# A change to a kernel

A Trainium2 kernel in Tile for eight cores. Each change is traced through the code before it is run; then its result is given, and at the end why.

## The inputs

From the reference program:

~~~python
D_MODEL = 1024
BATCH = 1
SEQ = 512
DEPTH = 1
N_HEADS = 8
HEAD_DIM = 64
ATTN_WIDTH = N_HEADS * HEAD_DIM
IDX_HEADS = 4
IDX_DIM = 64
TOPK_MAX = 256
Q_BLOCK = 128
POOL_WINDOWS = (2, 4, 8, 16)
POOL_GROUPS = 4
POOL_GROUP_DIM = 128
POOL_WIDTH = POOL_GROUPS * POOL_GROUP_DIM
D_FF = 2816
CONV_WIDTH = 3
EPS = 1e-6
N_MOD = 6
IN_SIZES = (ATTN_WIDTH, ATTN_WIDTH, ATTN_WIDTH,
            IDX_HEADS * IDX_DIM, IDX_DIM, IDX_HEADS,
            POOL_WIDTH,
            D_MODEL, D_MODEL)
IN_TOTAL = sum(IN_SIZES)
kernel_name = "hybrid_dsa_pool_convffn_block"
_drawn_inputs = setup_float32
def setup_float32(seed: int = 0) -> dict:
    key = jax.random.key(0)
    ks = jax.random.split(key, 20)
    f = jnp.float32
    D = D_MODEL
    nrm = lambda k, shape, fan: jax.random.normal(k, shape, f) * (fan ** -0.5)
    return {
        "x": jax.random.normal(ks[0], (BATCH, SEQ, D), f),
        "c": jax.random.normal(ks[1], (BATCH, D), f),
        "w_ada": nrm(ks[2], (DEPTH, D, N_MOD * D), D) * 0.5,
        "b_ada": jax.random.normal(ks[3], (DEPTH, N_MOD * D), f) * 0.02,
        "norm1_g": 1.0 + 0.05 * jax.random.normal(ks[4], (DEPTH, D), f),
        "w_in": nrm(ks[5], (DEPTH, D, IN_TOTAL), D),
        "q_norm_g": 1.0 + 0.05 * jax.random.normal(ks[6], (DEPTH, HEAD_DIM), f),
        "k_norm_g": 1.0 + 0.05 * jax.random.normal(ks[7], (DEPTH, HEAD_DIM), f),
        "w_attn_br": nrm(ks[8], (DEPTH, ATTN_WIDTH, D), ATTN_WIDTH),
        "w_pool_grp": nrm(ks[9], (DEPTH, POOL_GROUPS, POOL_GROUP_DIM, POOL_GROUP_DIM), POOL_GROUP_DIM),
        "pool_scale": 1.0 + 0.1 * jax.random.normal(ks[10], (DEPTH, POOL_WIDTH), f),
        "w_pool_br": nrm(ks[11], (DEPTH, POOL_WIDTH, D), POOL_WIDTH),
        "w_out": nrm(ks[12], (DEPTH, D, D), D),
        "norm2_g": 1.0 + 0.05 * jax.random.normal(ks[13], (DEPTH, D), f),
        "w_up": nrm(ks[14], (DEPTH, D, 2 * D_FF), D),
        "conv_w": nrm(ks[15], (DEPTH, CONV_WIDTH, 2 * D_FF), CONV_WIDTH),
        "conv_b": jax.random.normal(ks[16], (DEPTH, 2 * D_FF), f) * 0.02,
        "w_down": nrm(ks[17], (DEPTH, D_FF, D), D_FF),
    }
def setup_float32(seed=0):
    import zlib
    import numpy as np
    out = dict(_drawn_inputs(seed))
    spreads = {}
    factors = {'norm1_g': 3.005,
     'q_norm_g': 8.0,
     'k_norm_g': 8.0,
     'pool_scale': 3.569,
     'norm2_g': 3.736,
     'conv_b': 8.0}
    for name, (base, spread) in spreads.items():
        noise = np.random.default_rng([zlib.crc32(name.encode()), seed]).standard_normal(out[name].shape)
        drawn = base * np.exp(spread * noise) if base else spread * noise
        out[name] = __import__('jax').numpy.asarray(drawn.astype(out[name].dtype))
    for name, factor in factors.items():
        out[name] = (out[name] * factor).astype(out[name].dtype)
    return out
def setup_inputs():
    return {k: jnp.asarray(v).astype(jnp.bfloat16) for k, v in setup_float32(0).items()}
~~~

## The kernel

This version passes the check below. Parts that the changes do not touch are left out, as marked.

~~~python
import ml_dtypes
import numpy as np
import concourse.bass as bass
import concourse.tile as tile
from concourse import mybir
BF = mybir.dt.bfloat16
F32 = mybir.dt.float32
I16 = mybir.dt.int16
I32 = mybir.dt.int32
A = mybir.AluOpType
AF = mybir.ActivationFunctionType
X = mybir.AxisListType.X
# ... lines 13 to 28 left out
def _constants():
    eye = np.eye(128, dtype=np.float32)
    p = np.arange(128)
    ident = np.concatenate([eye, eye[:, :64] + eye[:, 64:]], 1)
# ... lines 33 to 63 left out
    causal = np.zeros((8, 64, 1024), np.float32)
# ... lines 65 to 78 left out
def kernel(tc: tile.TileContext, ins: dict, outs: list) -> None:
    nc = tc.nc
    V, S, T, P = nc.vector, nc.scalar, nc.tensor, nc.gpsimd
    out = outs[0]
    base_d, band_d, causal_d, aug_d, i2f_d, search_d, sel_d = [
        nc.inline_tensor(a, name=n) for a, n in zip(_constants(), ("cbase", "cband", "ccausal", "caug", "ci2f", "csearch", "csel"))
    ]
    with tc.sbuf_pool(name="sb", bufs=1) as sb, tc.psum_pool(name="ps", bufs=1) as pp, tc.manual_schedule():
        def sbt(shape, dt, name, tag=None):
            return sb.tile(shape, dt, name=name, tag=tag or name)
        def bank(i, name, shape=(128, 512), dt=F32):
            return pp.tile(list(shape), dt, name=name, tag=f"bank{i}")
        def load(dst, src):
            nc.sync.dma_start(out=dst, in_=src)
# ... lines 93 to 98 left out
        load(ct[:], ins["c"].rearrange("o p -> p o"))
        wa = sbt([128, 6144], BF, "wa")
        wad = ins["w_ada"][0]
        load(wa[:, 0:2048], wad[:, 0:2048])
        xo = sbt([64, 1024], BF, "xo")
        S.dma_start(out=xo[:], in_=ins["x"][0])
        cb = sbt([128, 256], BF, "cb")
        load(cb[:], base_d[:, :])
        ident, i2, negi = cb[:, 0:128], cb[:, 128:192], cb[:, 192:256]
# ... lines 108 to 110 left out
        S.dma_start(out=veca[0:8, :], in_=rows("norm1_g"))
        S.dma_start(out=veca[8:56, :], in_=rows("b_ada"))
        w_in = ins["w_in"][0].rearrange("(k p) n -> p k n", p=128)
        widx = sbt([128, 8, 324], BF, "widx")
# ... lines 115 to 123 stand in the diff
        kT = sbt([66, 512], BF, "kT")
        band = sbt([128, 272], BF, "band")
        csr = sbt([128, 768], BF, "csr")
        i2b, cntz, takz, later = csr[:, 0:128], csr[0:64, 128:192], csr[0:64, 192:256], csr[:, 256:768]
        csl = sbt([128, 32], F32, "csl")
        wg = sbt([128, 8, 256], BF, "wg")
        vecb = sbt([12, 128], BF, "vecb")
        cvv = sbt([8, 352], BF, "cvv")
# ... lines 132 to 137 left out
        w_down = ins["w_down"][0].rearrange("(r q) n -> q r n", r=8)
        wd = [sbt([128, 8, 1024], BF, f"wd{j}") for j in range(2)]
        def gate(dst):
            P.memset(dst, 0.0)
# ... lines 142 to 147 stand in the diff
            load(gqk[:, 1:2], ins["k_norm_g"].rearrange("o p -> p o"))
            aug = aug_d[bass.ds(pid, 1), :, :].rearrange("o p f -> (o p) f")
            load(qT[64:66, :], aug[:, 0:512])
            load(kT[64:66, :], aug[:, 512:1024])
            load(band[:], band_d[bass.ds(pid, 1), :, :].rearrange("o p f -> (o p) f"))
        def load_branches():
            load(vecb[0:8, :], rows("norm2_g"))
            load(vecb[8:12, :], rows("pool_scale"))
            load(cvv[0:2, :], ins["conv_b"].rearrange("o (h n) -> (o h) n", h=2)[:, bass.ds(pid * 352, 352)])
            cwd = ins["conv_w"][0].rearrange("j (h n) -> j h n", h=2)
            for j in range(3):
                load(cvv[2 + 2 * j : 4 + 2 * j, :], cwd[j, :, bass.ds(pid * 352, 352)])
            for i, off in enumerate((2372, 3396)):
                load(wg[:, :, 128 * i : 128 * i + 128], w_in[:, :, bass.ds(pid * 128 + off, 128)])
            load(wgrp[:], ins["w_pool_grp"][0].rearrange("g c d -> c g d"))
            load(wpb[:], ins["w_pool_br"][0].rearrange("(g d) n -> d g n", d=128))
            load(wa[:, 2048:6144], wad[:, 2048:6144])
            for h in range(2):
                load(wbr[64 * h : 64 * h + 64, :, :], ins["w_attn_br"][0].rearrange("(r d) n -> d r n", d=64))
            for h in range(2):
                load(xh[64 * h : 64 * h + 64, :], ins["x"][0, :, 512 * h : 512 * h + 512])
# ... lines 169 to 171 left out
        def load_down(j, parts):
            n = 128 if j < 2 else 96
            for c in parts:
                load(wd[j][0:n, 2 * c : 2 * c + 2, :], w_down[128 * j : 128 * j + n, 2 * c : 2 * c + 2, :])
        mg1 = sbt([128, 8, 16], F32, "mg1")
        mg2 = sbt([128, 8, 32], F32, "mg2")
# ... lines 178 to 188 left out
        with tc.collective(replica_groups=G, shared_outs=[t[:] for t in shared], sems=17) as cc:
            sems = list(cc.sems)
            warm_count = [0]
            def warm(b, n):
                warm_count[0] += 1
                t = bank(b, f"warm{warm_count[0]}")
                for _ in range(n):
                    T.matmul(t[:], lhsT=zero[:, 0:128], rhs=zero[:], start=True, stop=True)
            def send(dst, src, pattern="R p f -> S p R f"):
                s = sems.pop(0)
                return dst, s, cc.remote_dma_broadcast_einops(dst, src, remote_sem=s, repeat=pattern)
            def send_all(dst, src):
                s = sems.pop(0)
                return dst, s, cc.remote_dma_broadcast_einops(dst, src, remote_sem=s, rearrange="R p S f -> S p R f")
            def recv(handle):
                dst, s, inc = handle
                cc.wait_inc(s, inc, acquire=[dst])
            warm(7, 8)
            sc32 = sbt([128, 1], F32, "sc32")
            S.activation(sc32[:], ct[:], AF.Silu)
            scp = sbt([128, 2], BF, "scp")
            V.tensor_copy(scp[:, 0:1], sc32[:])
            V.tensor_tensor(out=scp[:, 1:2], in0=sc32[:], in1=scp[:, 0:1], op=A.subtract)
            def mod_partials(ps, first, n):
                for t in range(n):
                    for h in range(2):
                        T.matmul(
# ... lines 216 to 225 stand in the diff
            qb = sbt([128, 2, 2, 128], BF, "qb")
            P.memset(qb[:], 0.0)
            junk = sbt([128, 1024], BF, "junk")
            ss = sbt([64, 1], F32, "ss")
# ... lines 230 to 233 left out
            V.tensor_scalar(out=ms[:], in0=ss[:], scalar1=1.0 / 1024, scalar2=EPS, op0=A.mult, op1=A.add)
# ... lines 235 to 238 left out
            for i, step in enumerate(STEPS):
                P.tensor_scalar(out=i2w[:, i, :], in0=i2f[:], scalar1=step, scalar2=0.0, op0=A.mult, op1=A.add)
            dg = sbt([64, 2, 64], BF, "dg")
            V.tensor_scalar(out=dg[:, 0, :], in0=ident[0:64, 0:64], scalar1=rstd[:], scalar2=None, op0=A.mult)
            V.scalar_tensor_tensor(
                out=dg[:, 1, :], in0=ident[0:64, 0:64], scalar=rstd[:], in1=dg[:, 0, :], op0=A.mult, op1=A.subtract
            )
            psv = bank(2, "psv", (128, 56), BF)
# ... lines 247 to 257 stand in the diff
                        stop=h == 1,
                    )
            warm(7, 6)
            mod1 = sbt([128, 16], F32, "mod1")
            V.tensor_reduce(out=mod1[:], in_=mg1[:].rearrange("p r t -> p t r"), op=A.add, axis=X)
            V.tensor_tensor(out=mod1[:], in0=mod1[:], in1=vt[:, 8:24], op=A.add)
            a1 = sbt([128, 8], F32, "a1")
            V.scalar_tensor_tensor(
                out=a1[:], in0=mod1[:, 8:16], scalar=1.0, in1=vt[:, 0:8], op0=A.add, op1=A.mult
            )
# ... lines 268 to 287 stand in the diff
            psk = bank(2, "psk", (128, 64))
            psi = [bank(b, f"psi{m}", (128, 64)) for m, b in enumerate((0, 4))]
            psw = bank(3, "psw", (128, 4))
            def index_keys(which):
                for n in which:
                    src, k = parts[n]
                    for g in range(2):
                        T.matmul(
                            psk[64 * g : 64 * g + 64, :], lhsT=widx[:, k, 256:320], rhs=rows_of(src, k),
                            start=n == 0, stop=n == 15,
                        )
            def index_queries(which):
                for m in range(2):
                    for n in which:
                        src, k = parts[n]
                        T.matmul(
                            psi[m][:], lhsT=widx[:, k, 128 * m : 128 * m + 128], rhs=rows_of(src, k),
                            start=n == 0, stop=n == 15,
                        )
                for n in which:
                    src, k = parts[n]
                    for g in range(2):
                        T.matmul(
# ... lines 311 to 319 stand in the diff
            V.tensor_tensor(out=kp[:, 1, :], in0=psk[:], in1=kp[:, 0, :], op=A.subtract)
            x_ki = send(kiT[:].rearrange("p r h t -> p r (h t)"), kp[:].rearrange("p h t -> p (h t)"))
            x_h = [
                send(hT[:, 4 * i : 4 * i + 4, :, :], hhi[i][:].rearrange("p (k t) -> p k t", k=4), "R p k t -> S p k R t")
                for i in range(2)
            ]
            warm(7, 8)
            for g in range(2):
                rs = slice(64 * g, 64 * g + 64)
                for m in range(2):
                    S.copy(qb[rs, 0, m, rs], psi[m][rs, :])
                    V.tensor_tensor(out=qb[rs, 1, m, rs], in0=psi[m][rs, :], in1=qb[rs, 0, m, rs], op=A.subtract)
            wp = sbt([128, 2], F32, "wp")
# ... lines 333 to 353 stand in the diff
            qk = sbt([128, 4, 128], BF, "qk")
            def project(i, half):
                if i % 2 == 0 and half == 0:
                    psq[i // 2] = bank((0, 1)[i // 2], f"psq{i // 2}")
                p, o = psq[i // 2], 256 * (i % 2)
                for k in range(4 * half, 4 * half + 4):
                    T.matmul(
                        p[:, o : o + 256], lhsT=hT[:, k, 2 * i : 2 * i + 2, :].rearrange("p r t -> p (r t)"),
                        rhs=wq[:, k, :], start=k == 0, stop=k == 7,
                    )
            def squares(i):
                p, o = psq[i // 2], 256 * (i % 2)
                for j in range(2):
                    S.activation(
                        junk[:, 0:64], p[:, o + 64 * j : o + 64 * j + 64], AF.Square, accum_out=ssq[:, i, j : j + 1]
                    )
            def values(j):
                S.copy(
                    vu[:, 2 * j : 2 * j + 2, :], psq[j][:].rearrange("p (i c) -> p i c", i=2)[:, :, 128:256]
                )
            rq = sbt([128, 8], F32, "rq")
            rq2 = sbt([128, 8], F32, "rq2")
            def root():
# ... lines 377 to 383 left out
            def pool():
# ... lines 385 to 395 left out
                S.copy(plo[:], psp[:])
                x_pool.append(send(pooled[:], plo[:]))
            gq32 = sbt([64, 2], F32, "gq32")
            S.activation(gq32[:, 0:1], gqk[:, 0:1], AF.Copy, scale=0.125)
            S.copy(gq32[:, 1:2], gqk[:, 1:2])
            pst = []
            def scale(i):
                for j in range(2):
                    o = 256 * (i % 2) + 64 * j
                    S.activation(
                        qk[:, i, 64 * j : 64 * j + 64], psq[i // 2][:, o : o + 64], AF.Copy,
                        scale=rq2[:, 2 * i + j : 2 * i + j + 1],
                    )
            def turn(i):
                if not pst:
                    pst.append(bank(3, "pst", (64, 2, 512), BF))
                for j in range(2):
                    T.transpose(pst[0][:, j, 128 * i : 128 * i + 128], qk[:, i, 64 * j : 64 * j + 64], ident)
            def heads(j):
                S.activation((qT, kT)[j][0:64, :], pst[0][:, j, :], AF.Copy, scale=gq32[:, j : j + 1])
# ... lines 416 to 425 stand in the diff
                for j in range(3):
                    n = 128 if j < 2 else 96
                    S.copy(vt3[0:n, j, :], psv3[0:n, j, :])
            tg = sbt([128, 2, 512], F32, "tg")
            psg = {}
            def gates(j, half):
                if half == 0:
                    psg[j] = bank(7, f"psg{j}")
                for k in range(4 * half, 4 * half + 4):
                    T.matmul(
                        psg[j][:], lhsT=wg[:, k, 128 * j : 128 * j + 128], rhs=hT[:, k, :, :],
                        start=k == 0, stop=k == 7,
                    )
                if half:
                    S.activation(tg[:, j, :], psg[j][:], AF.Tanh, scale=0.5)
            wgT = sbt([128, 4, 128], BF, "wgT")
            wps = sbt([128, 4, 128], BF, "wps")
            def groups():
                psgt = bank(5, "psgt", (128, 4, 128), BF)
                for g in range(4):
                    T.transpose(psgt[:, g, :], wgrp[:, g, :], ident)
                S.copy(wgT[:], psgt[:])
                for g in range(4):
                    P.tensor_scalar(
                        out=wps[:, g, :], in0=wpb[:, g, :], scalar1=vt2[:, 8 + g : 9 + g], scalar2=0.0,
                        op0=A.mult, op1=A.add,
                    )
            weff = sbt([64, 8, 128], BF, "weff")
            def pool_weights(b):
                pse = bank(5, f"pse{b}", (64, 4, 128))
                for r in range(4):
                    g, h = (4 * b + r) // 2, r % 2
                    T.matmul(
                        pse[:, r, :], lhsT=wgT[:, g, 64 * h : 64 * h + 64], rhs=wps[:, g, :], start=True, stop=True
                    )
                S.copy(weff[:, 4 * b : 4 * b + 4, :], pse[:])
            psm2 = []
            mp2 = sbt([128, 32], F32, "mp2")
            def rest_of_mod(q):
                if not psm2:
                    psm2.append(bank(4, "psm2", (128, 32)))
# ... lines 467 to 492 stand in the diff
            V.tensor_copy(kb[:], bound[:].bitcast(I16))
            p1 = sbt([128, 1], F32, "p1")
            V.tensor_scalar(out=p1[:], in0=kb[:], scalar1=2.0, scalar2=7.0 - SPAN, op0=A.mult, op1=A.add)
            p2 = sbt([128, 4], F32, "p2")
            V.tensor_scalar(out=p2[:], in0=csl[:, 4:8], scalar1=kb[:], scalar2=None, op0=A.subtract)
            flip = sbt([128, 512], I16, "flip", tag="mg")
            key = sbt([128, 512], I16, "key", tag="h2")
            V.tensor_scalar(
                out=flip[:], in0=sbf[:].bitcast(I16), scalar1=0.0, scalar2=32767.0, op0=A.is_lt, op1=A.mult
# ... lines 502 to 504 left out
            V.tensor_scalar(out=e0[:], in0=sg[:], scalar1=-256.0, scalar2=None, op0=A.is_ge)
            T.matmul(pn[:, 1:2], lhsT=i2b, rhs=e0[:], start=True, stop=True)
# ... lines 507 to 509 left out
            V.tensor_scalar(out=ep[:], in0=pn[:, 1:2], scalar1=1.5, scalar2=p1[:], op0=A.is_ge, op1=A.mult)
            V.tensor_scalar(out=t4[0][:], in0=p2[:], scalar1=ep[:], scalar2=None, op0=A.add)
            nz = sbt([64, 2], F32, "nz")
            rz = sbt([64, 1], F32, "rz")
# ... lines 514 to 516 left out
            work1 = sbt([64, 512], F32, "work1", tag="r1")
            psz, psr = [], []
            def zeros1():
                psz.append(bank(4, "psz", (128, 4, 64), BF))
                for j in range(4):
                    T.transpose(psz[0][:, j, :], z[:, 128 * j : 128 * j + 128], ident[0:64, 0:64])
                S.copy(zT[:], psz[0][:])
            def zeros2():
                psr.append(bank(5, "psr", (64, 512)))
                for j in range(4):
                    T.matmul(
                        psr[0][:, 128 * j : 512], lhsT=zT[:, j, :], rhs=later[:, 0 : 512 - 128 * j],
                        start=j == 0, stop=False,
                    )
                T.matmul(psr[0][:], lhsT=cntz, rhs=z[:], start=False, stop=True)
            def zeros3():
                S.activation(zs[:], psr[0][:], AF.Sign, bias=rz[:], scale=-1.0)
# ... lines 534 to 543 stand in the diff
                ind = sbt([128, 3], BF, f"ind{i}")
                S.activation(ja[:], key[:], AF.Sign, bias=t4[i][:, 2:3], scale=-1.0, accum_out=acc[:, 2:3])
                for c in range(2):
                    V.tensor_scalar(
# ... lines 548 to 567 stand in the diff
                for c in range(3):
# ... lines 569 to 585 stand in the diff
            )
            above = sbt([64, 512], BF, "above", tag="finb")
            ch = sbt([64, 1], F32, "ch")
            V.tensor_scalar(
                out=above[:], in0=key[0:64, :], scalar1=hi[:], scalar2=None, op0=A.is_gt, op1=A.add, accum_out=ch[:]
            )
            work = sbt([64, 512], F32, "work")
            V.scalar_tensor_tensor(
                out=work[:], in0=above[:], scalar=TAKEN, in1=work1[:], op0=A.mult, op1=A.add
            )
            more = sbt([64, 4], F32, "more")
            V.tensor_scalar(
                out=more[:, 0:1], in0=ch[:], scalar1=128.0, scalar2=nz[:, 1:2], op0=A.subtract, op1=A.mult
# ... lines 599 to 601 left out
            V.max(m8[:], work[:])
            V.tensor_scalar(
                out=sent[:], in0=csl[0:64, 24:32], scalar1=more[:, 0:1], scalar2=HUGE, op0=A.is_ge, op1=A.mult
            )
            V.tensor_scalar(out=more[:, 1:2], in0=more[:, 0:1], scalar1=0.0, scalar2=8.0, op0=A.max, op1=A.min)
            V.tensor_tensor(out=more[:, 2:3], in0=more[:, 0:1], in1=more[:, 1:2], op=A.not_equal)
            V.tensor_tensor(out=m8[:], in0=m8[:], in1=sent[:], op=A.add)
            V.match_replace(work[:], m8[:], work[:], TAKEN)
            T.matmul(pn[0:1, 6:7], lhsT=more[:, 2:3], rhs=csl[0:64, 3:4], start=True, stop=True)
# ... lines 611 to 635 stand in the diff
                T.matmul(pssc[i][:, 0:w], lhsT=qT[:, 128 * i : 128 * i + 128], rhs=kT[:, 0:w], start=True, stop=False)
# ... lines 637 to 643 stand in the diff
                for h in range(2):
                    T.matmul(
                        pssc[i][64 * h : 64 * h + 64, 0:w], lhsT=negi[0:64, :], rhs=mk[:, 2 * i + h, 0:w],
                        start=False, stop=True,
                    )
            recv(x_pool[0])
            psyp = bank(2, "psyp")
            def pool_branch(half):
                for r in range(4 * half, 4 * half + 4):
                    T.matmul(psyp[:], lhsT=weff[:, r, :], rhs=pooled[:, r, :], start=r == 0, stop=r == 7)
# ... lines 654 to 660 left out
            pso = bank(4, "pso", (128, 256))
# ... lines 662 to 687 left out
            def send_o(h):
                rs = slice(64 * h, 64 * h + 64)
                V.tensor_copy(ob[rs, :], pso[rs, :])
                return send(oall[rs], ob[rs, :])
# ... lines 692 to 696 left out
            S.copy(pT[:, 3, :, :], pspt[3][:])
# ... lines 698 to 703 left out
            S.copy(pT[:, 1, 0:2, :], pspt[1][:, 0:2, :])
            x_o = [send_o(1)]
            flip_p(0)
            V.tensor_copy(pT[:, 0, 0, :], pspt[0][:, 0, :])
            attend(1)
# ... lines 709 to 714 stand in the diff
            recv(x_mg2)
            mod2 = sbt([128, 32], F32, "mod2")
            V.tensor_reduce(out=mod2[:], in_=mg2[:].rearrange("p r t -> p t r"), op=A.add, axis=X)
            V.tensor_tensor(out=mod2[:], in0=mod2[:], in1=vt[:, 24:56], op=A.add)
            b2 = mod2[:, 8:16]
            a2 = sbt([128, 8], F32, "a2")
            V.scalar_tensor_tensor(
                out=a2[:], in0=mod2[:, 16:24], scalar=1.0, in1=vt2[:, 0:8], op0=A.add, op1=A.mult
            )
            gb = sbt([128, 2, 8], BF, "gb")
            S.activation(gb[:, 0, :], mod2[:, 0:8], AF.Copy, scale=0.5)
            S.copy(gb[:, 1, :], mod2[:, 24:32])
            grow = sbt([128, 2, 512], F32, "grow")
            def gate_rows(j):
                psgr = bank((3, 7)[j], f"psgr{j}")
                for h in range(2):
                    for k in range(4):
                        T.matmul(
                            psgr[64 * h : 64 * h + 64, 128 * k : 128 * k + 128],
                            lhsT=gb[:, j, 4 * h + k : 4 * h + k + 1].to_broadcast([128, 64]),
                            rhs=ident, start=True, stop=True,
                        )
# ... lines 737 to 745 stand in the diff
                for r in range(8):
                    T.matmul(
                        psy[:], lhsT=wbr[64 * h : 64 * h + 64, r, :], rhs=oall[64 * h : 64 * h + 64, r, :],
                        start=r == 0, stop=r == 7,
                    )
                cs = slice(256 * h, 256 * h + 256)
                V.scalar_tensor_tensor(
                    out=mt[:, cs], in0=tg[:, 0, cs], scalar=1.0, in1=psy[:], op0=A.add, op1=A.mult
# ... lines 754 to 760 stand in the diff
            pso2 = bank(0, "pso2")
            for k in range(8):
                for h in range(2):
                    T.matmul(
# ... lines 765 to 767 left out
            warm(6, 6)
            x1 = sbt([128, 512], F32, "x1")
            x1b = sbt([128, 512], BF, "x1b")
            xg = sbt([128, 512], F32, "xg", tag="s0")
            ss2 = sbt([128, 2], F32, "ss2")
            for c in range(2):
                cs = slice(256 * c, 256 * c + 256)
                V.tensor_tensor(out=xg[:, cs], in0=grow[:, 0, cs], in1=pso2[:, cs], op=A.mult)
                V.tensor_tensor(out=x1b[:, cs], in0=xg[:, cs], in1=xh[:, cs], op=A.add)
                S.activation(junk[:, cs], x1b[:, cs], AF.Square, accum_out=ss2[:, c : c + 1])
            pss2 = bank(1, "pss2", (128, 1))
            for c in range(2):
                T.matmul(pss2[:], lhsT=i2f[:], rhs=ss2[:, c : c + 1], start=c == 0, stop=c == 1)
            ms2 = sbt([128, 1], F32, "ms2")
            V.tensor_scalar(out=ms2[:], in0=pss2[:], scalar1=1.0 / 1024, scalar2=EPS, op0=A.mult, op1=A.add)
            rstd2 = sbt([128, 1], F32, "rstd2")
            P.tensor_tensor(out=rstd2[:], in0=ms2[:], in1=mhalf[:, 0:1], op=A.pow)
            warm(6, 4)
            dg2 = sbt([128, 64], BF, "dg2")
            V.tensor_scalar(out=dg2[:], in0=i2, scalar1=rstd2[:], scalar2=None, op0=A.mult)
            h2 = sbt([128, 8, 64], BF, "h2")
            x_h2 = []
            for h in range(2):
                psh = bank((2, 3)[h], f"psh{h}", (128, 4, 64))
                for k in range(4):
                    T.matmul(
# ... lines 794 to 811 stand in the diff
            wd.append(sbt([128, 8, 1024], BF, "wd2", tag="wout"))
            gate(wd[2][0:1, 0, 0:1])
            load_down(2, range(4))
            P.tensor_tensor(out=x1[:], in0=xg[:], in1=xh[:], op=A.add)
            warm(2, 10)
            psu = {}
            order = [(j, h) for j in range(3) for h in range(2)]
            for b, jh in zip((0, 4, 5, 6, 7, 1), order):
                psu[jh] = bank(b, f"psu{jh[0]}{jh[1]}")
            def up(jh, half, tokens=slice(0, 512)):
                j, h = jh
                n = 128 if j < 2 else 96
                c0 = 352 * h + 128 * j
                for k in range(4):
                    kk = 4 * half + k
                    T.matmul(
                        psu[jh][0:n, tokens], lhsT=wup[:, kk, c0 : c0 + n],
                        rhs=h2T[half][:, tokens.start // 64 : tokens.stop // 64, 64 * k : 64 * k + 64],
                        start=kk == 0, stop=kk == 7,
                    )
            act = sbt([128, 3, 512], BF, "act", tag="wg")
            cva = sbt([128, 6, 512], F32, "cva", tag="wa")
            saa = sbt([128, 2, 512], F32, "saa", tag="pexp")
            x_a = {}
            def conv(j):
# ... lines 837 to 853 stand in the diff
            psd = bank(2, "psd")
            def down(j):
                n = 128 if j < 2 else 96
                for r in range(8):
                    for h in range(2):
                        T.matmul(
                            psd[64 * h : 64 * h + 64, :], lhsT=actA[j][0:n, r, :],
                            rhs=wd[j][0:n, r, 512 * h : 512 * h + 512],
# ... lines 862 to 869 stand in the diff
                down(j)
            fin = sbt([128, 512], F32, "fin", tag="r1")
            finb = sbt([128, 2, 256], BF, "finb")
            x_f = []
            for c in range(2):
                cs = slice(256 * c, 256 * c + 256)
                V.tensor_tensor(out=fin[:, cs], in0=grow[:, 1, cs], in1=psd[:, cs], op=A.mult)
                V.tensor_tensor(out=finb[:, c, :], in0=fin[:, cs], in1=x1[:, cs], op=A.add)
                x_f.append(send(fall[c][:], finb[:, c, :]))
# ... lines 879 to 883 left out
~~~

## The check

Each version is built for the chip and then run in the instruction-level simulator with its race detector on. The run must end, and the outputs must be finite and agree with the reference within bounds. A version can fail by a data race, a semaphore race, a deadlock, NaN or inf, wrong values, a read of memory that it has not written, or a refusal by the build. The simulator fills memory that was never written with NaN and refuses most reads of bytes that still belong to an earlier tile. Tile gives a tile its slot at its first write; tiles of one tag take their slots in the order in which the code first writes them, while other ready work may be reordered; a deadlock over slots is found when the kernel is built.

## Change 1, to the kernel above

~~~diff
--- before.py
+++ after.py
@@ -115,9 +115,7 @@
         load(widx[:], w_in[:, :, 1536:1860])
         pid = nc.sync.partition_id()
         causal = sbt([64, 1024], BF, "causal")
-        load(causal[:], causal_d[bass.ds(pid, 1), :, :].rearrange("o p f -> (o p) f"))
         i2f = sbt([128, 128], F32, "i2f")
-        load(i2f[:], i2f_d[:, :])
         wq = sbt([128, 8, 256], BF, "wq")
         gqk = sbt([64, 2], BF, "gqk")
         qT = sbt([66, 512], BF, "qT")
@@ -142,6 +140,8 @@
         def load_heads():
             for i, off in enumerate((0, 512, 1024, 1860)):
                 load(wq[:, :, 64 * i : 64 * i + 64], w_in[:, :, bass.ds(pid * 64 + off, 64)])
+            load(causal[:], causal_d[bass.ds(pid, 1), :, :].rearrange("o p f -> (o p) f"))
+            load(i2f[:], i2f_d[:, :])
             load(csr[:], search_d[:, :])
             load(csl[:], sel_d[bass.ds(pid, 1), :, :].rearrange("o p f -> (o p) f"))
             load(gqk[:, 0:1], ins["q_norm_g"].rearrange("o p -> p o"))
@@ -216,10 +216,13 @@
                             ps[:, t : t + 1], lhsT=wa[:, 128 * (first + t) : 128 * (first + t) + 128],
                             rhs=scp[:, h : h + 1], start=h == 0, stop=h == 1,
                         )
-            psm = bank(0, "psm", (128, 16))
-            mod_partials(psm, 0, 16)
+            psm = bank(0, "psm", (128, 32))
+            for t in range(16):
+                T.matmul(
+                    psm[:, 2 * t : 2 * t + 2], lhsT=wa[:, 128 * t : 128 * t + 128], rhs=scp[:], start=True, stop=True
+                )
             mp1 = sbt([128, 16], F32, "mp1")
-            V.tensor_copy(mp1[:], psm[:])
+            V.tensor_reduce(out=mp1[:], in_=psm[:].rearrange("p (t h) -> p t h", h=2), op=A.add, axis=X)
             x_mg1 = send(mg1[:], mp1[:])
             gate(wq[0:1, 0, 0:1])
             load_heads()
@@ -247,11 +250,11 @@
             T.transpose(psv[:], veca[:], ident[0:56, 0:56])
             vt = sbt([128, 56], F32, "vt")
             S.copy(vt[:], psv[:])
-            psx = bank(1, "psx")
+            psx = [bank(b, f"psx{i}", (128, 256)) for i, b in enumerate((1, 5))]
             for k in range(8):
                 for h in range(2):
                     T.matmul(
-                        psx[:, 64 * k : 64 * k + 64],
+                        psx[k // 4][:, 64 * (k % 4) : 64 * (k % 4) + 64],
                         lhsT=xo[:, 128 * k : 128 * k + 128],
                         rhs=dg[:, h, :],
                         start=h == 0,
@@ -268,20 +271,19 @@
             h32 = [sbt([128, 256], F32, f"h32{i}") for i in range(2)]
             hhi = [sbt([128, 256], BF, f"hhi{i}") for i in range(2)]
             hlo = [sbt([128, 256], BF, f"hlo{i}") for i in range(2)]
-            for i in range(2):
-                for j in range(4):
-                    k = 4 * i + j
-                    dst, src = h32[i][:, 64 * j : 64 * j + 64], psx[:, 64 * k : 64 * k + 64]
-                    if j < 2 + i:
-                        V.tensor_scalar(
-                            out=dst, in0=src, scalar1=a1[:, k : k + 1], scalar2=mod1[:, k : k + 1],
-                            op0=A.mult, op1=A.add,
-                        )
-                    else:
-                        S.activation(dst, src, AF.Identity, scale=a1[:, k : k + 1], bias=mod1[:, k : k + 1])
-                S.copy(hhi[i][:], h32[i][:])
-            for i in range(2):
-                V.tensor_tensor(out=hlo[i][:], in0=h32[i][:], in1=hhi[i][:], op=A.subtract)
+            def spread(column):
+                return column.rearrange("p (k o) -> p k o", o=1).to_broadcast([128, 4, 64])
+            def blocks(t):
+                return t[:].rearrange("p (k t) -> p k t", k=4)
+            V.tensor_tensor(out=blocks(h32[0]), in0=blocks(psx[0]), in1=spread(a1[:, 0:4]), op=A.mult)
+            V.tensor_tensor(out=blocks(h32[0]), in0=blocks(h32[0]), in1=spread(mod1[:, 0:4]), op=A.add)
+            V.tensor_copy(hhi[0][:], h32[0][:])
+            V.tensor_tensor(out=hlo[0][:], in0=h32[0][:], in1=hhi[0][:], op=A.subtract)
+            for k in range(4, 8):
+                c = slice(64 * k - 256, 64 * k - 192)
+                S.activation(h32[1][:, c], psx[1][:, c], AF.Identity, scale=a1[:, k : k + 1], bias=mod1[:, k : k + 1])
+            S.copy(hhi[1][:], h32[1][:])
+            V.tensor_tensor(out=hlo[1][:], in0=h32[1][:], in1=hhi[1][:], op=A.subtract)
             parts = [(src, k) for src in (hhi, hlo) for k in range(8)]
             def rows_of(src, k):
                 return src[k // 4][:, 64 * (k % 4) : 64 * (k % 4) + 64]
@@ -311,9 +313,9 @@
                             psw[64 * g : 64 * g + 64, :], lhsT=rows_of(src, k), rhs=widx[:, k, 320:324],
                             start=n == 0, stop=n == 15,
                         )
-            index_keys(range(0, 8))
+            index_keys(range(0, 4))
             index_queries(range(0, 4))
-            index_keys(range(8, 16))
+            index_keys(range(4, 16))
             index_queries(range(4, 16))
             kp = sbt([128, 2, 64], BF, "kp")
             S.copy(kp[:, 0, :], psk[:])
@@ -333,21 +335,25 @@
             for g in range(2):
                 rs = slice(64 * g, 64 * g + 64)
                 V.tensor_copy(wp[rs, :], psw[rs, :].rearrange("p (j g) -> p j g", g=2)[:, :, g])
+            dwp = sbt([128, 2, 128], F32, "dwp")
+            for j in range(2):
+                V.tensor_scalar(out=dwp[:, j, :], in0=i2f[:], scalar1=wp[:, j : j + 1], scalar2=None, op0=A.mult)
+            awp = sbt([128, 2], F32, "awp")
+            V.scalar_tensor_tensor(out=awp[:], in0=wp[:], scalar=-1.0, in1=wp[:], op0=A.mult, op1=A.max)
             recv(x_ki)
             for x in x_h:
                 recv(x)
             gate(vecb[0:1, 0:1])
             load_branches()
-            load_down(0, range(4))
+            load_down(0, range(2))
             psl = [bank((5, 1)[j], f"psl{j}") for j in range(2)]
             for j in range(2):
                 for n, (qh, kh) in enumerate(((0, 0), (1, 0), (0, 1))):
                     T.matmul(psl[j][:], lhsT=qb[:, qh, j, :], rhs=kiT[:, :, kh, :], start=n == 0, stop=n == 2)
-            s0 = sbt([128, 512], F32, "s0")
+            r0 = sbt([128, 512], F32, "r0", tag="s0")
             r1 = sbt([128, 512], F32, "r1")
-            V.tensor_scalar(out=s0[:], in0=psl[0][:], scalar1=0.0, scalar2=wp[:, 0:1], op0=A.max, op1=A.mult)
-            S.activation(r1[:], psl[1][:], AF.Relu)
-            V.scalar_tensor_tensor(out=s0[:], in0=r1[:], scalar=wp[:, 1:2], in1=s0[:], op0=A.mult, op1=A.add)
+            S.activation(r0[:], psl[0][:], AF.Relu)
+            V.tensor_scalar(out=r1[:], in0=psl[1][:], scalar1=0.0, scalar2=None, op0=A.max)
             psq = {}
             ssq = sbt([128, 4, 2], F32, "ssq")
             vu = sbt([128, 4, 128], BF, "vu")
@@ -416,10 +422,10 @@
             vt2 = sbt([128, 12], F32, "vt2")
             vt3 = sbt([128, 3, 8], F32, "vt3")
             def vectors():
-                psv2 = bank(3, "psv2", (128, 12), BF)
+                psv2 = bank(4, "psv2", (128, 12), BF)
                 T.transpose(psv2[:], vecb[:], ident[0:12, 0:12])
                 S.copy(vt2[:], psv2[:])
-                psv3 = bank(3, "psv3", (128, 3, 8), BF)
+                psv3 = bank(4, "psv3", (128, 3, 8), BF)
                 for j in range(3):
                     n = 128 if j < 2 else 96
                     T.transpose(psv3[0:n, j, :], cvv[:, 128 * j : 128 * j + n], ident[0:8, 0:8])
@@ -467,26 +473,28 @@
                 mod_partials(psm2[0][:, 8 * q : 8 * q + 8], 16 + 8 * q, 8)
                 if q == 3:
                     S.copy(mp2[:], psm2[0][:])
+            pss = bank(6, "pss")
+            T.matmul(pss[:], lhsT=i2b[0:64, :], rhs=causal[:, 0:512], start=True, stop=False)
+            for j, r in enumerate((r0, r1)):
+                T.matmul(pss[:], lhsT=dwp[:, j, :], rhs=r[:], start=False, stop=j == 1)
+            most = sbt([128, 2], F32, "most")
+            for j, r in enumerate((r0, r1)):
+                V.tensor_reduce(out=most[:, j : j + 1], in_=r[:], op=A.max, axis=X)
+            am = sbt([128, 2], BF, "am")
+            V.tensor_tensor(out=am[:], in0=most[:], in1=awp[:], op=A.mult)
+            pn = bank(2, "pn", (128, 8))
+            for j in range(2):
+                T.matmul(pn[:, 0:1], lhsT=i2b, rhs=am[:, j : j + 1], start=j == 0, stop=j == 1)
             for half in range(2):
                 project(0, half)
-            am = sbt([128, 1], BF, "am")
-            V.tensor_reduce(out=am[:], in_=s0[:], op=A.max, axis=X, apply_absolute_value=True)
-            pss = bank(6, "pss")
-            T.matmul(pss[:], lhsT=i2b[0:64, :], rhs=causal[:, 0:512], start=True, stop=False)
-            T.matmul(pss[:], lhsT=i2f[:], rhs=s0[:], start=False, stop=True)
-            pn = bank(2, "pn", (128, 8))
-            T.matmul(pn[:, 0:1], lhsT=i2b, rhs=am[:], start=True, stop=True)
-            squares(0)
-            for half in range(2):
-                project(1, half)
-            project(2, 0)
+            project(1, 0)
             sbf = sbt([128, 512], BF, "sbf", tag="x1b")
             S.copy(sbf[:], pss[:])
             scr = sbt([128, 4, 512], BF, "scr", tag="grow")
             ja, jb, z, zsel = scr[:, 0, :], scr[:, 1, :], scr[0:64, 2, :], scr[0:64, 3, :]
             sg = sbt([128, 1], F32, "sg")
             S.activation(ja[:], pss[:], AF.Sign, bias=csl[:, 0:1], accum_out=sg[:])
-            squares(1)
+            squares(0)
             bound = sbt([128, 1], BF, "bound")
             V.tensor_copy(bound[:], pn[:, 0:1])
             kb = sbt([128, 1], F32, "kb")
@@ -534,10 +542,10 @@
                 S.activation(zsel[:], zs[:], AF.Relu, scale=-TAKEN)
                 P.tensor_tensor(out=work1[:], in0=work0[:], in1=zsel[:], op=A.subtract)
             gaps = [
-                [lambda: project(2, 1), lambda: project(3, 0), lambda: project(3, 1), lambda: squares(2), vectors],
-                [zeros1, lambda: squares(3), lambda: values(0), root, lambda: warm(3, 4), zeros2],
-                [zeros3, lambda: values(1), lambda: gates(0, 0), lambda: warm(3, 1)],
-                [groups, lambda: scale(0), lambda: gates(0, 1)],
+                [zeros1, lambda: project(1, 1), lambda: project(2, 0), lambda: project(2, 1), lambda: squares(1)],
+                [lambda: values(0), zeros2, lambda: squares(2), lambda: warm(3, 1)],
+                [lambda: project(3, 0), lambda: project(3, 1), zeros3],
+                [lambda: squares(3), lambda: values(1), root, groups, lambda: gates(0, 0)],
             ]
             for i in range(4):
                 acc = sbt([128, 3], F32, f"acc{i}")
@@ -548,20 +556,11 @@
                         out=jb[:], in0=key[:], scalar1=t4[i][:, c : c + 1], scalar2=None, op0=A.is_le, op1=A.add,
                         accum_out=acc[:, c : c + 1],
                     )
-                if i == 0:
-                    V.tensor_scalar(
-                        out=nz[:, 0:1], in0=pn[0:64, 1:2], scalar1=1.0, scalar2=csl[0:64, 1:2],
-                        op0=A.not_equal, op1=A.mult,
-                    )
-                    V.tensor_scalar(out=nz[:, 1:2], in0=nz[:, 0:1], scalar1=-1.0, scalar2=None, op0=A.mult)
-                    V.tensor_scalar(
-                        out=rz[:], in0=sg[0:64, :], scalar1=-0.5, scalar2=-128.0 - 1023.5, op0=A.mult, op1=A.add
-                    )
                 if i < 3:
                     pre = sbt([128, 4], F32, f"pre{i}")
                     V.tensor_tensor(out=pre[:], in0=t4[i][:], in1=csl[:, 12 + 4 * i : 16 + 4 * i], op=A.add)
                 V.tensor_tensor(out=ind[:], in0=acc[:], in1=csl[:, 8:11], op=A.is_le)
-                if i == 0:
+                if i == 1:
                     S.copy(work0[:], pss[0:64, :])
                 for step in gaps[i]:
                     step()
@@ -569,17 +568,26 @@
                     T.matmul(
                         pn[:, 2 + i : 3 + i], lhsT=i2w[:, i, :], rhs=ind[:, c : c + 1], start=c == 0, stop=c == 2
                     )
+                if i == 0:
+                    V.tensor_scalar(
+                        out=rz[:], in0=sg[0:64, :], scalar1=-0.5, scalar2=-128.0 - 1023.5, op0=A.mult, op1=A.add
+                    )
+                if i == 2:
+                    V.tensor_scalar(
+                        out=nz[:, 0:1], in0=pn[0:64, 1:2], scalar1=1.0, scalar2=csl[0:64, 1:2],
+                        op0=A.not_equal, op1=A.mult,
+                    )
+                    V.tensor_scalar(out=nz[:, 1:2], in0=nz[:, 0:1], scalar1=-1.0, scalar2=None, op0=A.mult)
                 if i < 3:
                     V.tensor_tensor(
                         out=t4[i + 1][:], in0=pre[:], in1=pn[:, 2 + i : 3 + i].to_broadcast([128, 4]), op=A.add
                     )
+            gates(0, 1)
             pool()
-            for i in (1, 2, 3):
+            for i in range(2):
                 scale(i)
-            for half in range(2):
-                gates(1, half)
-            for q in range(2):
-                rest_of_mod(q)
+            vectors()
+            warm(7, 2)
             hi = sbt([64, 1], F32, "hi")
             V.scalar_tensor_tensor(
                 out=hi[:], in0=pn[0:64, 5:6], scalar=t4[3][0:64, 3:4], in1=nz[:, 0:1], op0=A.add, op1=A.mult
@@ -611,25 +619,31 @@
             flag = sbt([1, 1], I32, "flag")
             S.copy(flag[:], pn[0:1, 6:7])
             wide = nc.values_load(flag[:], engines=[mybir.EngineType.DVE], min_val=0, max_val=64)
+            mask = sbt([64, 512], BF, "mask")
+            def make_mask():
+                V.scalar_tensor_tensor(
+                    out=mask[:], in0=work[:], scalar=csl[0:64, 2:3], in1=causal[:, 512:1024], op0=A.is_gt, op1=A.max
+                )
+            make_mask()
             with tc.If(wide > 0):
                 for i in range(16):
                     src = work0 if i == 0 else work
                     V.max(m8[:], src[:])
                     V.match_replace(work[:], m8[:], src[:], TAKEN)
-            mask = sbt([64, 512], BF, "mask")
-            V.scalar_tensor_tensor(
-                out=mask[:], in0=work[:], scalar=csl[0:64, 2:3], in1=causal[:, 512:1024], op0=A.is_gt, op1=A.max
-            )
+                make_mask()
             x_mk = send(mk[:], mask[:])
+            for i in (2, 3):
+                scale(i)
             for i in range(4):
                 turn(i)
             for j in range(2):
                 heads(j)
-            for q in (2, 3):
-                rest_of_mod(q)
-            x_mg2 = send(mg2[:], mp2[:])
+            for half in range(2):
+                gates(1, half)
             gate(wout[0:1, 0, 0:1])
             load(wout[:], ins["w_out"][0].rearrange("(k p) n -> p k n", p=128))
+            for q in range(4):
+                rest_of_mod(q)
             pssc = [bank(b, f"pssc{i}") for i, b in enumerate((4, 3, 0, 1))]
             for i in (3, 2, 0, 1):
                 w = 128 * (i + 1)
@@ -637,7 +651,7 @@
             for b in range(2):
                 pool_weights(b)
             S.activation(tiny[:], tiny[:], AF.Exp)
-            warm(7, 4)
+            x_mg2 = send(mg2[:], mp2[:])
             recv(x_mk)
             for i in (3, 2, 1, 0):
                 w = 128 * (i + 1)
@@ -709,6 +723,8 @@
             attend(0)
             x_o.append(send_o(0))
             S.activation(tiny[:], tiny[:], AF.Silu)
+            gate(wd[0][0:1, 4, 0:1])
+            load_down(0, range(2, 4))
             warm(6, 4)
             yp = sbt([128, 512], F32, "yp")
             V.scalar_tensor_tensor(out=yp[:], in0=tg[:, 1, :], scalar=1.0, in1=psyp[:], op0=A.add, op1=A.mult)
@@ -737,9 +753,6 @@
                 S.copy(grow[:, j, :], psgr[:])
             mg = sbt([128, 512], BF, "mg")
             mt = sbt([128, 512], F32, "mt")
-            for j in range(2):
-                gate_rows(j)
-            warm(6, 5)
             for h, x in zip((1, 0), x_o):
                 recv(x)
                 psy = bank((4, 5)[h], f"psy{h}", (128, 256))
@@ -754,7 +767,9 @@
                 )
                 V.tensor_tensor(out=mg[:, cs], in0=mt[:, cs], in1=yp[:, cs], op=A.add)
             x_m = send_all(mT[:], mg[:].rearrange("p (s t) -> p s t", s=8))
-            warm(6, 6)
+            for j in range(2):
+                gate_rows(j)
+            warm(6, 4)
             recv(x_m)
             gate(wd[1][0:1, 0, 0:1])
             load_down(1, range(4))
@@ -794,18 +809,15 @@
                         psh[:, k, :], lhsT=x1b[64 * h : 64 * h + 64, 128 * k : 128 * k + 128],
                         rhs=dg2[64 * h : 64 * h + 64, :], start=True, stop=True,
                     )
-                for k in range(4):
-                    kk = 4 * h + k
-                    if k % 2:
-                        V.tensor_scalar(
-                            out=h2[:, kk, :], in0=psh[:, k, :], scalar1=a2[:, kk : kk + 1],
-                            scalar2=b2[:, kk : kk + 1], op0=A.mult, op1=A.add,
+                if h:
+                    for k in range(4):
+                        S.activation(
+                            h2[:, 4 + k, :], psh[:, k, :], AF.Identity, scale=a2[:, 4 + k : 5 + k],
+                            bias=b2[:, 4 + k : 5 + k],
                         )
-                    else:
-                        S.activation(
-                            h2[:, kk, :], psh[:, k, :], AF.Identity, scale=a2[:, kk : kk + 1],
-                            bias=b2[:, kk : kk + 1],
-                        )
+                else:
+                    V.tensor_tensor(out=blocks(h32[0]), in0=psh[:], in1=spread(a2[:, 0:4]), op=A.mult)
+                    V.tensor_tensor(out=h2[:, 0:4, :], in0=blocks(h32[0]), in1=spread(b2[:, 0:4]), op=A.add)
                 x_h2.append(send(h2T[h][:], h2[:, 4 * h : 4 * h + 4, :].rearrange("p k t -> p (k t)")))
             for x in x_h2:
                 recv(x)
@@ -837,17 +849,23 @@
                 n = 128 if j < 2 else 96
                 t = [cva[0:n, 2 * j + h, :] for h in range(2)]
                 sa = saa[0:n, j % 2, :]
+                def taps(h, lo, hi):
+                    u = psu[(j, h)]
+                    S.activation(
+                        t[h][:, lo:hi], u[0:n, lo:hi], AF.Identity, scale=vt3[0:n, j, 6 + h : 7 + h],
+                        bias=vt3[0:n, j, h : h + 1],
+                    )
+                    for back, row in ((1, 4), (2, 2)):
+                        c = slice(max(lo, back), hi)
+                        V.scalar_tensor_tensor(
+                            out=t[h][:, c], in0=u[0:n, c.start - back : c.stop - back],
+                            scalar=vt3[0:n, j, row + h : row + h + 1], in1=t[h][:, c], op0=A.mult, op1=A.add,
+                        )
                 for h in range(2):
-                    u = psu[(j, h)]
+                    if j and h:
+                        up((j, h), 0)
                     up((j, h), 1)
-                    S.activation(
-                        t[h], u[0:n, :], AF.Identity, scale=vt3[0:n, j, 6 + h : 7 + h], bias=vt3[0:n, j, h : h + 1]
-                    )
-                    for back, row in ((1, 4), (2, 2)):
-                        V.scalar_tensor_tensor(
-                            out=t[h][:, back:512], in0=u[0:n, 0 : 512 - back],
-                            scalar=vt3[0:n, j, row + h : row + h + 1], in1=t[h][:, back:512], op0=A.mult, op1=A.add,
-                        )
+                    taps(h, 0, 512)
                 S.activation(sa, t[0], AF.Silu)
                 V.tensor_tensor(out=act[0:n, j, :], in0=sa, in1=t[1], op=A.mult)
                 x_a[j] = send_all(actA[j][0:n], act[0:n, j, :].rearrange("p (s t) -> p s t", s=8))
@@ -862,8 +880,9 @@
                             start=(j == 0 and r == 0), stop=(j == 2 and r == 7),
                         )
             for j in range(3):
-                for h in range(2):
-                    up((j, h), 0)
+                up((j, 0), 0)
+                if j == 0:
+                    up((j, 1), 0)
                 conv(j)
             for j in range(3):
                 recv(x_a[j])
~~~

### Trace

1. Hunks in order.
- causal and i2f loads move into `load_heads()`.
- psm (bank 0) grows to 32 columns, and a reduce replaces the copy.
- psx splits over banks 1 and 5; h32/hhi/hlo are rebuilt with `spread` and `blocks`.
- `index_keys` is split at 4 instead of 8.
- dwp and awp are new. s0 becomes r0 (tag "s0"), and the weights move into the matmul. `load_down(0, range(2))` loads only half.
- psv2 and psv3 move from bank 3 to bank 4.
- pss, am and pn are reordered, as are the projections.
- `gaps` is reshuffled: `vectors` leaves the list, `zeros1` moves to gap 0, `groups` stays in gap 3.
- rz, nz and the work0 copy move within the loop.
- After the loop come `gates(0, 1)`, `pool()`, `scale(0..1)`, `vectors()` and `warm(7, 2)`.
- The mask is made before the If and again inside it; `rest_of_mod` and the x_mg2 send move later.
- The rest of wd[0] loads late; `gate_rows` moves; h2, conv and up are regrouped.

2. Does i2f arrive before its first printed read? `load_heads()` follows `x_mg1`, and the reader `P.tensor_scalar(out=i2w[:, i, :], in0=i2f[:]...` is written later. Lines 230 to 238 also follow. Program order gives the dependency, so this closes.

3. psm: t=0 writes columns 0:2, t=7 writes 14:16, t=15 writes 30:32, each with start and stop both True. `"p (t h) -> p t h"` with h=2 reduces to [128, 16], the sum of the high and low products of scp. That is the old value. The Vector engine has a single PSUM input here.

4. psx: k=0 goes to psx[0] columns 0:64, k=3 to 192:256, k=4 to psx[1] 0:64, k=7 to 192:256. Readers: `blocks(psx[0])` is [128, 4, 64], as is `spread(a1[:, 0:4])`. For k=4 the activation slice is 0:64, for k=7 it is 192:256. Bank 5 next serves psl0, after those activations. All 256 columns of each h32 are written before hhi and hlo read them.

5. `index_keys(range(0, 4))` starts psk at n=0 and `range(4, 16)` stops it at n=15. psi and psw lie in banks 0, 4 and 3, so the open groups do not share a bank.

6. Scores: the old form summed i2f over s0 = relu0·wp0 + relu1·wp1. The new form has `dwp[:, j, :]` = i2f scaled by wp per contraction row, times r0 and r1 in one pss group: start on causal, stop at j=1. The algebra matches. awp is max(-wp, wp), so `most` times awp, summed over j in pn column 0, bounds the score. r0 and r1 are nonnegative, and both are written before use.

7. Are z's transposes early in gap 0? Lines 502 to 504, 507 to 509 and 514 to 516, where z may be written, are left out, but all precede the loop; nothing printed places a write of z after it.

8. Projections: psq[0] begins at project(0, 0), project(1, 0) is followed by project(1, 1) in gap 0, project(2, ·) is in gap 0 and project(3, ·) in gap 2. squares(0) follows project(0), squares(1) follows project(1), squares(2) is in gap 1, squares(3) in gap 3. values(0) needs i=0 and 1, values(1) needs i=2 and 3. Each producer precedes its reader. project(0) and project(1) write columns 0:256 and 256:512 of psq[0] in turn, with no two groups interleaved.

9. `vectors` has moved. Who reads what it writes? Its writes are `S.copy(vt2[:], psv2[:])` and the vt3 copies. Readers of vt2: a2 (late) and, inside `groups`, `scalar1=vt2[:, 8 + g : 9 + g]` for wps. vt3 is read in `conv` (late).
Old order: gap 0 ended with `vectors`, gap 3 held `groups`, so the write came first.
New order: gap 3 is `[..., root, groups, lambda: gates(0, 0)]`, run at i=3 by `for step in gaps[i]: step()`. `vectors()` stands after the loop, past `gates(0, 1)`, `pool()` and two `scale` calls.

10. Does any other line write vt2 earlier? It is `sbt([128, 12], F32, "vt2")` with its own tag, declared directly above `def vectors()`, and the only printed write is the copy in that function. The hidden bodies of `root` (377 to 383) and `pool` (385 to 395) precede the declaration, so they likely do not write vt2, and `pool` runs after gap 3 anyway. Could scheduling rescue the order? Dependencies follow the trace: at the time `groups` is traced, vt2 has no writer, so its four `P.tensor_scalar` reads wait on nothing that produces vt2. The later copy becomes a write after a read. Columns 8:12 of vt2 are therefore read while unwritten, for g=0 through g=3, on every core.

11. What follows from it: wps would hold NaN in the simulator's fill, passing to weff and psyp. The refused or unwritten read is met before that, since vt2 has had no write at that point.

12. Remaining places. Among others, bank 4 runs psi1, psz, psv2, psv3, psm2, pssc0, and each is read before the next one's first write. Bank 7 runs psg0, closed by the Tanh in gates(0, 1), then warm, psg1 and later psgr1. mp2 is complete at q=3, before its send. The mask is rewritten inside the If from the reduced `work`, and the send follows. wd[0] blocks 4 to 7 get `load_down(0, range(2, 4))` before `down(0)`. In `conv`, (1, 1) and (2, 1) get half 0 before half 1. All close.

13. Weighing: the arithmetic rewrites hold, and the bank order holds where printed. The one fault is certain on every schedule: `groups` reads vt2 before `vectors` writes it. The forecast is a read of memory never written, ahead of any NaN further downstream.

Verdict before the run: it reads memory that it has not written, or goes out of bounds (chance of passing: 3 in 100).

### Result

The version read memory that it had not written, or went out of bounds.

~~~text
concourse.bass_interp.WorkerFailure: Worker process crashed during simulation: 2 (exit code 1), 3 (exit code 1), 5 (exit code 1), 6 (exit code 1), 7 (exit code 1)
Worker 2 raised RuntimeError: Attempt to read data for sbuf tensor vt2_453 (id: 82) accessed memory that's uninitialized
(The other workers' errors are in this exception's `raised`, and on stderr.)
~~~

## Trying a fix

Steps 9 and 10 found this fault. The message's vt2_453 is the [128, 12] tile "vt2", whose columns 8:12 `groups` reads at i=3, before `vectors()` writes it; Worker 2 reports it. Running `vectors` in gap 3 just ahead of `groups` supplies that write.

~~~diff
--- before.py
+++ after.py
@@ -546,5 +546,5 @@
                 [lambda: values(0), zeros2, lambda: squares(2), lambda: warm(3, 1)],
                 [lambda: project(3, 0), lambda: project(3, 1), zeros3],
-                [lambda: squares(3), lambda: values(1), root, groups, lambda: gates(0, 0)],
+                [lambda: squares(3), lambda: values(1), root, vectors, groups, lambda: gates(0, 0)],
             ]
             for i in range(4):
@@ -587,5 +587,4 @@
             for i in range(2):
                 scale(i)
-            vectors()
             warm(7, 2)
             hi = sbt([64, 1], F32, "hi")
~~~

The copy into vt2 now precedes all four reads in `groups`, and vt3 is still written before `conv`. In bank 4, psv2 and psv3 follow psz, which `zeros1` has copied out in gap 0, and precede psm2. vecb and cvv were loaded before the loop, and no tile is added. What remains is a fault past the old stopping point: the looser score bound, or the regrouped h2 and `conv`. Chance of passing: 88 in 100.

The patched version passed the check.

The run confirms the order of `vectors` before `groups`, and shows no other fault under this check; the patched version was not run on a chip. The patch cures the fault. It gives up one part of the change, the call of `vectors` after the loop. By code order gap 2, or the end of gap 1, would also put the write before the reads. The other hunks were not tested one by one.

## Why change 1 failed

Tile takes dependencies in code order: a read traced before any write of its tile has no producer to wait for, and the later copy becomes only a write after a read. That comes from the code and the stated behaviour of Tile. Before the change, `vectors` ended the list of gap 0, and that protected the reads.

A chip would be harmed too (not run): wps would be built from stale SBUF bytes and reach weff and psyp, giving wrong numbers.

The trace in hindsight. The forecast was right, by the real cause. Steps 9 and 10 decided it, and they hold; the patched version moves only that one call and passes.

Step 8 holds on recount. Step 5 is false in "so the open groups do not share a bank": the two halves `psk[64 * g : 64 * g + 64, :]` are open together in bank 2, and those of psw in bank 3. It does no harm, because the halves lie in different quadrants, and the Trainium skill's PSUM page holds groups in different quadrants of one bank to be independent.

Step 7 rested on left-out lines for the write of z, and step 2 in part on lines 230 to 238. The first result settles the doubt in step 11: the simulator refused the read itself, before any NaN travelled on.

To carry over. When a change moves a deferred helper between call lists, list every reader of the buffers it writes, including readers inside other helpers, and check that its call still comes first in code order.
